# A change to a kernel

A Trainium2 kernel in raw Bass. Each change is traced through the code before it is run; then its result is given, and at the end why.

## The inputs

From the reference program:

~~~python
D_MODEL = 1024
BATCH = 1
SEQ = 256
DEPTH = 2
HY_WIDTH = D_MODEL // 4
HY_GROUPS = 4
ATT_WIDTH = D_MODEL // 2
ATT_HEADS = 4
ATT_HEAD_DIM = ATT_WIDTH // (2 * ATT_HEADS)
POOL_WINDOWS = (2, 4, 8, 16)
POOL_WIDTH = D_MODEL - HY_WIDTH - ATT_WIDTH
POOL_GROUP = POOL_WIDTH // len(POOL_WINDOWS)
IN_WIDTH = 3 * HY_WIDTH + 3 * ATT_WIDTH + POOL_WIDTH
ROPE_THETA = 500000.0
ROPE_DIM = ATT_HEAD_DIM // 4
Q_BLOCK = 128
HY_EMB = 33
HY_BANDS = (HY_EMB - 1) // 2
HY_FILTER_HIDDEN = 64
HY_DECAY_TARGET = 1e-2
HY_FAST_DECAY = 0.3
HY_SLOW_DECAY = 1.5
HY_SHIFT = 0.0
N_GROUPS = 4
EXPERTS_PER_GROUP = 4
N_EXPERTS = N_GROUPS * EXPERTS_PER_GROUP
TOP_K_IN_GROUP = 2
D_EXPERT = 256
PLE_DIM = 256
LN_EPS = 1e-5
RMS_EPS = 1e-5
DN_ALPHA = (2 * DEPTH) ** 0.25
DN_BETA = (8 * DEPTH) ** -0.25
MEM_LEN = 256
N_MIXERS = 2
N_LAYERS_A = (DEPTH + 1) // 2
N_LAYERS_B = DEPTH // 2
MEM_HEADS = 4
MEM_HEAD_DIM = 128
MEM_W = MEM_HEADS * MEM_HEAD_DIM
CHUNK = 128
A_WIDTH = D_MODEL
def setup_inputs(seed=0):
    out = dict(first_inputs(seed))
    for name, value in second_inputs(seed + 1).items():
        if name != "x":
            out[name + "_2"] = value
    return out
def setup_inputs(seed=0):
    import zlib
    import numpy as np
    out = dict(_drawn_inputs(seed))
    spreads = {}
    factors = {'moe_bgf': 3.57,
     'ple_bg': 3.264,
     'mem_norm_g_2': 2.699,
     'mem_qn_g_2': 3.821,
     'mem_kn_g_2': 4.442,
     'b_q_norm_g_2': 5.398,
     'b_qn_g_2': 4.496,
     'b_kn_g_2': 5.039,
     'moe_b_expert_2': 5.022}
    for name, (base, spread) in spreads.items():
        noise = np.random.default_rng([zlib.crc32(name.encode()), seed]).standard_normal(out[name].shape)
        drawn = base * np.exp(spread * noise) if base else spread * noise
        out[name] = jnp.asarray(drawn.astype(out[name].dtype))
    for name, factor in factors.items():
        out[name] = (out[name] * factor).astype(out[name].dtype)
    return out
~~~

## The kernel

This version passes the check below. Parts that the changes do not touch are left out, as marked.

~~~python
from contextlib import ExitStack
import concourse.bass as bass
from concourse import mybir
F32 = mybir.dt.float32
F32R = mybir.dt.float32r
I32 = mybir.dt.int32
ALU = mybir.AluOpType
ACT = mybir.ActivationFunctionType
X_AXIS = mybir.AxisListType.X
P = 128
T = 256
TB = T // P
D = 1024
DC = D // P
DEPTH = 2
UNIT = 2048
RING = 4
PARTS = 3
TURN = 12
# ... lines 20 to 32 left out
    def tick(self, key):
        self.n += self.step
        self.values[key] = self.n
        return self.sem, self.step
    def at(self, key):
        return self.sem, self.values.get(key, self.step)
class LoopSignal:
    def __init__(self, sem, values):
        self.sem, self.values, self.n = sem, values, 0
    def tick(self, key):
        self.n += 1
        self.values[key] = self.n
        self.values["per pass"] = max(self.n, self.values.get("per pass", 1))
# ... lines 46 to 51 stand in the diff
    def slot(self):
        return self.unit % RING
    def part(self):
        return self.unit % PARTS
    def landed(self):
        return (self.turns * (TURN // RING) + (self.unit // RING + 1)) * 32
    def count(self, ahead):
        return self.turns * TURN + (self.unit + ahead)
    def early(self, ahead):
        return type(self.turns) is int and self.turns == 0 and self.unit + ahead <= 0
# ... lines 62 to 64 left out
    def go(self, ins):
        self.n += 1
        ins.then_inc(self.sem, 1)
    def sync(self):
        self.eng.wait_ge(self.sem, self.n)
    def do(self, ins):
        self.go(ins)
        self.sync()
# ... lines 73 to 75 left out
    def go(self, ins):
        self.n += 1
        self.values["per pass"] = max(self.n, self.values.get("per pass", 1))
        ins.then_inc(self.sem, 1)
    def sync(self):
        self.eng.wait_ge(self.sem, self.p * self.values.get("per pass", 1) + self.n)
    def do(self, ins):
        self.go(ins)
        self.sync()
def strips_of(n, w=512):
    return [(a, min(w, n - a)) for a in range(0, n, w)]
LINEARS = {
# ... lines 88 to 91 left out
def program(nc, A, seen):
    ctx = ExitStack()
    with ctx:
# ... lines 95 to 107 left out
        def sb(name, shape, at, dt=F32, base=[0]):
# ... lines 109 to 123 left out
        WH = sb("w_hi", [P, PARTS, UNIT], region(PARTS * UNIT * 4), F32R)
        WL = sb("w_lo", [P, PARTS, UNIT], region(PARTS * UNIT * 4), F32R)
# ... lines 126 to 133 left out
        TH = sb("t_hi", [P, 12, T], th_at, F32R)
# ... lines 135 to 149 left out
        KEY = small.take("key", [P, 2])
        JP = small.take("jp", [P, 2])
# ... lines 152 to 160 left out
        at = [0]
# ... lines 162 to 165 left out
        IDENT, LOWER, ONES, IOTA, UPPER1, CMASK = (const(P) for _ in range(6))
# ... lines 167 to 218 left out
        HH, HL = (z.take(n, [P, TB, D], F32R) for n in ("tok_hi", "tok_lo"))
        XH, XL = (z.take(n, [P, DC, P], F32R) for n in ("xs_hi", "xs_lo"))
        YH, YL = (z.take(n, [P, D], F32R) for n in ("ys_hi", "ys_lo"))
        ST, SP = z.take("sel_t", [P, T], F32R), z.take("sel", [P, TB, P], F32R)
        PKROW = z.take("key_row", [P, T])
        DG = z.take("key_diag", [P, TB, P])
        RW, RWH, RWL = z.take("rw", [P, DC, 36]), z.take("rw_hi", [P, DC, 36], F32R), z.take("rw_lo", [P, DC, 36], F32R)
        AH, AL = (z.take(n, [P, 2, P], F32R) for n in ("act_hi", "act_lo"))
        SIL, GLU = z.take("silu", [P, 256]), z.take("glu", [P, 256])
        ZR = z.take("zeros", [P, P], F32R)
        GS = z.take("gate_sel", [P, 8])
        GH, GL = (z.take(n, [P, TB, 8], F32R) for n in ("gate_hi", "gate_lo"))
# ... lines 231 to 238 left out
        BK = [ctx.enter_context(nc.psum_tensor(f"bank{i}", [P, 512], F32)) for i in range(8)]
        raw_in = [sem(f"raw_in{i}") for i in range(RING)]
        hi_done = sem("hi_done")
        split_done = sem("split_done")
        unit_used = sem("unit_used")
# ... lines 244 to 251 left out
        small_ready = signal("small_ready")
        scores_ready, negmax_ready, probs_ready = signal("scores_ready"), signal("negmax_ready"), signal("probs_ready")
        weights_ready, pturned, at_ready = signal("weights_ready"), signal("pturned"), signal("at_ready")
        heads_ready, heads_taken = signal("heads_ready"), signal("heads_taken")
        dve_ready = signal("dve_ready")
        act_ready = signal("act_ready")
        pool_ready = signal("pool_ready")
        class MoeSignals:
# ... lines 260 to 266 stand in the diff
        moe_signals = [MoeSignals(L) for L in range(4)]
        chain_sem = {n: sem(f"chain_{n}") for n in ("dve", "act", "pool", "pe")}
        for n in chain_sem:
            seen.setdefault(n, {})
        EPG = [4, 4, 8, 8]
        NR = [20, 20, 36, 36]
# ... lines 273 to 280 left out
        def linear_shape(key):
            chunks, n, w = LINEARS[key.rstrip("01")]
            per_unit = 2 if w == 1024 else 4
            return chunks, strips_of(n, w), per_unit
        block = ctx.enter_context(nc.Block())
        @block.sync
        def _(sp):
            s = Stream()
            def load(dst_src):
                if not s.early(1 - RING):
                    sp.wait_ge(split_done, s.count(1 - RING))
                for dst, src in dst_src:
                    sp.dma_start(dst, src).then_inc(raw_in[s.slot()], 16)
                s.unit += 1
            def load_linear(key):
                chunks, strips, per_unit = linear_shape(key)
                w = DRAM_W[key]
                for n0, width in strips:
                    for c0 in range(0, chunks, per_unit):
# ... lines 300 to 303 left out
            def load_pass(L, group):
                w1, w3, w2 = MOE_W[L]
                def up(e, half):
                    dst = RAW[:, s.slot(), :].rearrange("p (k m n) -> p k m n", k=4, m=2)
                    load([(dst[:, :, m, :], w[bass.ds(group * EPG[L] + e, 1), half * 512:half * 512 + 512, :]
                           .rearrange("a (k p) n -> p (a k) n", p=P)) for m, w in enumerate((w1, w3))])
                def down(e):
                    dst = RAW[:, s.slot(), :].rearrange("p (k n) -> p k n", k=2)
                    src = w2[bass.ds(group * EPG[L] + e, 1), :, :].rearrange("a (k p) n -> p (a k) n", p=P)
                    load([(dst[:, k:k + 1, :], src[:, k:k + 1, :]) for k in range(2)])
                for e in range(EPG[L]):
                    up(e, 0)
                    up(e, 1)
                    if e:
                        down(e - 1)
                down(EPG[L] - 1)
            def load_experts(L):
                turns = EPG[L] * 3 // TURN
                start, unit = s.turns, s.unit
# ... lines 323 to 325 left out
                with sp.Fori(1, passes) as p:
                    group = sp.value_load(TAB[0:1, bass.ds(p + 1, 1)], min_val=0, max_val=3)
                    s.unit, s.turns = unit, start + p * turns
                    load_pass(L, group)
                s.unit, s.turns = unit, sp.snap(start + passes * turns)
# ... lines 331 to 345 left out
        def _(pool):
            ch = Chain(pool, chain_sem["pool"])
# ... lines 348 to 387 left out
            def hyena(L):
# ... lines 389 to 422 left out
                pool.nop().then_inc(*pool_ready.tick(("conv", L)))
# ... lines 424 to 464 left out
        def _(pe):
# ... lines 466 to 471 left out
            def three(out, ah, al, bh, bl, start, stop, loose=False):
                pe.matmul(out, ah, bh, start=start, stop=False, skip_group_check=loose)
                pe.matmul(out, ah, bl, start=False, stop=False, skip_group_check=loose)
                return pe.matmul(out, al, bh, start=False, stop=stop, skip_group_check=loose)
# ... lines 476 to 487 left out
            def linear(key, th=TH, tl_=TL):
                chunks, strips, per_unit = linear_shape(key)
                for i, (n0, width) in enumerate(strips):
# ... lines 491 to 494 left out
                    for c0 in range(0, chunks, per_unit):
                        pe.wait_ge(split_done, s.count(1))
                        for c in range(per_unit):
                            for (tb, j), b in banks.items():
                                w = min(width, 512)
                                a = c * width + j * 512
                                ins = three(BK[b][:, 0:w], th[:, c0 + c, tb * P:(tb + 1) * P],
                                            tl_[:, c0 + c, tb * P:(tb + 1) * P], WH[:, s.part(), a:a + w],
                                            WL[:, s.part(), a:a + w], c0 + c == 0, c0 + c == chunks - 1)
                        ins.then_inc(unit_used, 1)
                        s.unit += 1
                    for (tb, j), b in banks.items():
                        owner[b] = (evac_d if tb else evac_a).at((key, i))
            def attention(key, rounds, score, value):
# ... lines 509 to 516 left out
                for r, (qb, kbs, heads, step, probs, at_) in enumerate(rounds):
# ... lines 518 to 521 left out
                    for h in range(heads):
                        for kb in range(kbs):
                            n = h * kbs + kb
                            ins = pe.transpose(BK[4 + n // 4][:, (n % 4) * P:(n % 4) * P + P],
                                               probs[:, h * step, kb * P:(kb + 1) * P], IDENT)
# ... lines 527 to 537 left out
            def experts(L):
                m = moe_signals[L]
                E = EPG[L]
                turns = E * 3 // TURN
                pe.wait_ge(*dve_ready.at(("rw", L)))
                claim(6, 7)
                for tb in range(TB):
                    for c in range(DC):
                        t_ = slice(tb * P, tb * P + P)
                        ins = three(BK[6][:, tb * 64:tb * 64 + NR[L]], TH[:, c, t_], TL[:, c, t_],
                                    RWH[:, c, 0:NR[L]], RWL[:, c, 0:NR[L]], c == 0, c == DC - 1)
                ins.then_inc(*small_ready.tick(("logits", L)))
# ... lines 550 to 555 left out
                pe.matmul(R[:, 8:12], ONES, OH4[:, 1, :], start=False, stop=True)\
                    .then_inc(*small_ready.tick(("ranks", L)))
# ... lines 558 to 560 left out
                ins.then_inc(*small_ready.tick(("keyrow", L)))
                if L < DEPTH:
                    pe.wait_ge(*params_in["p"].at(L))
                    turn(("p", L), PT, 2, [])
                    linear(f"ple_g{L}")
                    pe.wait_ge(*turn_lo.at((("p", L), 0)))
                    linear(f"ple_p{L}", PTH, PTL)
# ... lines 568 to 607 stand in the diff
                        for f in range(2):
                            for half in range(2):
                                a = f * 1024 + half * 512
                                ins = three(BK[4 + half][:, :], AH[:, f, :], AL[:, f, :], WH[:, s.part(), a:a + 512],
                                            WL[:, s.part(), a:a + 512], e == 0 and f == 0, e == E - 1 and f == 1,
# ... lines 613 to 636 stand in the diff
            for L in range(DEPTH):
                turn(("h", L), X, DC, [dve_ready.at("ln0" if L == 0 else ("ln2", 0))])
                pe.wait_ge(*turn_lo.at((("h", L), 3)))
                linear(f"w_in{L}")
                turn(("qk", L), U[:, :, 768:1792], 8, [dve_ready.at(("rope", L))], low=False)
                pe.wait_ge(*turn_hi.at((("qk", L), 3)))
                rounds = [(qb, 2, 2, 2, PA, ATA) for qb in range(TB) for _ in range(2)]
                def score(r, i, out):
                    qb, h, c = r // 2, 2 * (r % 2) + i // 2, i % 2
                    part = slice(64 * c, 64 * c + 64)
                    return pe.matmul(out, QKT[part, h, qb * P:(qb + 1) * P], QKT[part, 4 + h, :], start=True, stop=True)
# ... lines 648 to 652 left out
                for g in range(4):
# ... lines 654 to 659 left out
                    if g % 2:
                        ins.then_inc(*small_ready.tick(("pool", L, g // 2)))
                        owner[b] = act_ready.at(("pool", L, g // 2))
                for q in range(2):
                    pe.wait_ge(*act_ready.at(("pool", L, q)))
# ... lines 665 to 669 left out
                ins.then_inc(*small_ready.tick(("pool2", L)))
# ... lines 671 to 673 left out
                pe.matmul(BK[7][0:64, 0:T], FW1[:, :], ZT[:, :], start=True, stop=True)\
                    .then_inc(*small_ready.tick(("f1", L)))
                pe.wait_ge(*act_ready.at(("sin1", L)))
                pe.matmul(BK[7][0:64, T:2 * T], FW2[:, :], H1[:, :], start=True, stop=True)\
                    .then_inc(*small_ready.tick(("f2", L)))
                pe.wait_ge(*act_ready.at(("sin2", L)))
# ... lines 680 to 682 left out
                ins.then_inc(*small_ready.tick(("f3", L)))
                owner[4] = owner[5] = dve_ready.at(("filt", L))
                pe.wait_ge(*act_ready.at(("fsq", L)))
# ... lines 686 to 689 left out
                ins.then_inc(*small_ready.tick(("energy", L)))
# ... lines 691 to 697 left out
                b0, b1 = slice(0, P), slice(P, 2 * P)
# ... lines 699 to 702 left out
                spectrum(BK[6][:, 0:HY], DC2, b0, fsum).then_inc(*small_ready.tick(("kspec", L)))
# ... lines 704 to 710 left out
                spectrum(BK[2][:, HY:2 * HY], DS_, b1, vv).then_inc(*small_ready.tick(("vspec", L)))
# ... lines 712 to 718 left out
                ins.then_inc(*small_ready.tick(("conv", L)))
# ... lines 720 to 740 left out
            for g in range(2):
# ... lines 742 to 744 left out
                ins.then_inc(*small_ready.tick(("ws", g)))
# ... lines 746 to 751 left out
            for g in range(8):
# ... lines 753 to 757 left out
                if g % 2:
                    ins.then_inc(*small_ready.tick(("spatial", g // 2)))
# ... lines 760 to 780 left out
            for what, src, rot in (("q", lambda h: QQ[:, :, 192 * h:192 * h + P], lambda h: QQ[:, :, 192 * h + P:192 * h + 192]),
                                   ("k", lambda h: KV[:, :, 256 * h:256 * h + P], lambda h: KRP[:, :, 64 * h:64 * h + 64])):
                for h2 in range(4):
                    for part, f in (("n", src), ("r", rot)):
# ... lines 785 to 792 left out
                        ins.then_inc(*turned.tick((what, part, h2)))
# ... lines 794 to 811 left out
        def _(act):
            s = Stream()
            ch = Chain(act, chain_sem["act"])
            def split(width=UNIT):
                act.wait_ge(raw_in[s.slot()], s.landed())
                if not s.early(1 - PARTS):
                    act.wait_ge(unit_used, s.count(1 - PARTS))
                act.activation(WH[:, s.part(), 0:width], RAW[:, s.slot(), 0:width], ACT.Copy).then_inc(hi_done, 1)
                s.unit += 1
            def turn(key, chunks, dst, free=None):
                if free is not None:
                    act.wait_ge(*free)
                for g in range(chunks // 2):
                    act.wait_ge(*turned.at((key, g)))
                    act.activation(dst[:, 2 * g:2 * g + 2, :],
                                   BK[4 + g % 2][:, :].rearrange("p (c t) -> p c t", c=2), ACT.Copy)\
                       .then_inc(*turn_hi.tick((key, g)))
            def linear(key, evac):
                chunks, strips, per_unit = linear_shape(key)
                ends = []
                def ahead(i):
                    for _ in range(chunks // per_unit):
                        split(per_unit * strips[i][1])
                    ends.append(s.count(0))
                ahead(0)
                for i, (n0, width) in enumerate(strips):
                    if i + 1 < len(strips):
                        ahead(i + 1)
                    act.wait_ge(unit_used, ends[i])
# ... lines 841 to 845 left out
            def copy_to(dst):
                return lambda n0, w, bank: act.activation(dst[:, 0, n0:n0 + w], bank[:, 0:w], ACT.Copy)
            def root(key, n):
                act.wait_ge(*dve_ready.at(("var", key)))
                act.activation(RT[:, 0:n], RS[:, 0:n], ACT.Sqrt).then_inc(*act_ready.tick(("root", key)))
            def attention(key, rounds, scale):
                for r, (qb, kbs, heads, step, probs, at_) in enumerate(rounds):
# ... lines 853 to 855 left out
                    for i in range(4):
# ... lines 857 to 859 left out
                        ch.go(ins)
                    ch.sync()
                    act.nop().then_inc(*probs_ready.tick((key, r)))
# ... lines 863 to 866 left out
                    for b in range((n + 3) // 4):
                        k = min(4, n - 4 * b)
                        ch.go(act.activation(at_[:, 4 * b:4 * b + k, :],
                                             BK[4 + b][:, 0:k * P].rearrange("p (c t) -> p c t", t=P), ACT.Copy))
                    ch.sync()
                    act.nop().then_inc(*at_ready.tick((key, r)))
            def experts(L):
                m = moe_signals[L]
                E = EPG[L]
                turns = E * 3 // TURN
# ... lines 877 to 879 left out
                act.activation(RWH[:, :, 0:NR[L]], RW[:, :, 0:NR[L]], ACT.Copy).then_inc(*act_ready.tick(("rwh", L)))
                act.activation(HH[:, :, :], src[:, :, :], ACT.Copy).then_inc(*act_ready.tick(("hh", L)))
                turn(("h1", L), DC, TH)
                act.wait_ge(*dve_ready.at(("diffs", L)))
                act.activation(r1[:, :, 0:4], r2[:, :, 0:4], ACT.Exp).then_inc(*act_ready.tick(("exp4", L)))
                act.wait_ge(*dve_ready.at(("diff2", L)))
                act.activation(v[1][:, :], v[0][:, :], ACT.Exp).then_inc(*act_ready.tick(("exp2", L)))
                if L < DEPTH:
                    turn(("p", L), 2, PTH)
                    def sig(n0, w, bank):
                        act.wait_ge(*evac_d.at((f"ple_g{L}", n0 // 512)))
                        ch.do(act.activation(SG[:, 0, n0:n0 + w], SG[:, 0, n0:n0 + w], ACT.Sigmoid))
                        return act.activation(SG[:, 1, n0:n0 + w], SG[:, 1, n0:n0 + w], ACT.Sigmoid)
                    linear(f"ple_g{L}", sig)
                    linear(f"ple_p{L}", lambda n0, w, bank: act.activation(Y[:, 0, n0:n0 + w], bank[:, 0:w], ACT.Copy))
# ... lines 895 to 928 stand in the diff
                linear(f"w_in{L}", copy_to(U))
                act.wait_ge(*evac_d.at((f"w_in{L}", 4)))
                turn(("qk", L), 8, QKT)
                act.wait_ge(*dve_ready.at(("lamd", L)))
                act.activation(LAM[:, 2:4], LAM[:, 0:2], ACT.Exp).then_inc(*act_ready.tick(("lam", L)))
                attention(("att", L), [(qb, 2, 2, 2, PA, ATA) for qb in range(TB) for _ in range(2)], 64 ** -0.5)
                for q in range(2):
                    act.wait_ge(*small_ready.at(("pool", L, q)))
                    act.activation(YPT[:, 2 * q:2 * q + 2, :], BK[4 + q][0:64, :].rearrange("p (c t) -> p c t", c=2),
                                   ACT.Copy).then_inc(*act_ready.tick(("pool", L, q)))
                for i, h in ((1, H1), (2, H2)):
                    act.wait_ge(*dve_ready.at((f"arg{i}", L)))
                    act.activation(h[:, :], ARG[:, :], ACT.Sin, scale=6.2831845).then_inc(*act_ready.tick((f"sin{i}", L)))
                act.wait_ge(*dve_ready.at(("filt", L)))
                act.activation(YF[:, :, :].rearrange("p (a b) c -> p a (b c)", a=2), FF[:, :, :], ACT.Square)\
                    .then_inc(*act_ready.tick(("fsq", L)))
                act.wait_ge(*dve_ready.at(("energy", L)))
                act.activation(PA[:, 0, :], PA[:, 0, :], ACT.Sqrt).then_inc(*act_ready.tick(("energy", L)))
                for qb in range(TB):
                    root(("subln", L, qb), 4)
                turn(("cat", L), 8, TH)
# ... lines 950 to 954 left out
            turn("mem", DC, TH)
# ... lines 956 to 958 left out
            for g in range(2):
                act.wait_ge(*turned.at(("mk", g)))
                act.activation(MKT[:, 2 * g:2 * g + 2, :], BK[4 + g][:, :].rearrange("p (c t) -> p c t", c=2), ACT.Copy)\
                   .then_inc(*turn_hi.tick(("mk", g)))
            root(("n1", 2), 2)
            def mem_attention(L, qt, probs, at_):
                root(("qm", L), 8)
                for g in range(2):
                    act.wait_ge(*turned.at((("qm", L), g)))
                    act.activation(qt[:, 2 * g:2 * g + 2, :], BK[4 + g][:, :].rearrange("p (c t) -> p c t", c=2),
                                   ACT.Copy, scale=MEMG[:, L - 2:L - 1]).then_inc(*turn_hi.tick((("qm", L), g)))
                attention(("mem", L), [(qb, 2, 4, 1, probs, at_) for qb in range(TB)], P ** -0.5)
            turn(("n1", 2), DC, TH)
            def gelu(n0, w, bank):
                f = ACT.Gelu if n0 < 2 * D else ACT.Copy
                other = BK[BK.index(bank) + 1]
                ch.do(act.activation(UV[:, 0, n0:n0 + w], bank[:, 0:w], f))
# ... lines 976 to 979 left out
            turn(("cat", 2), 12, TH)
# ... lines 981 to 984 left out
            turn(("n1", 3), DC, TH)
            linear("b_in", copy_to(ZB))
            root("bq", 4)
            turn("cq", 4, TH)
            linear("q_up", copy_to(QQ))
            turn("ckv", 2, TH)
# ... lines 991 to 993 left out
            ch.do(act.activation(TRIG[:, 0:2, :, :], TRIG[:, 2:4, :, :], ACT.Sin, scale=6.2831845))
            act.nop().then_inc(*act_ready.tick("trig"))
# ... lines 996 to 998 left out
            for what, dn, dr in (("q", QTN, QTR), ("k", KTN, KTR)):
                for h2 in range(4):
                    for part, dst, rowsn in (("n", dn, P), ("r", dr, 64)):
                        act.wait_ge(*turned.at((what, part, h2)))
                        act.activation(dst[0:rowsn, 2 * h2:2 * h2 + 2, :],
                                       BK[4 + n % 2][0:rowsn, :].rearrange("p (c t) -> p c t", c=2), ACT.Copy)\
                           .then_inc(*turn_hi.tick((what, part, h2)))
# ... lines 1006 to 1012 left out
        def _(dve):
            s = Stream()
            ch = Chain(dve, chain_sem["dve"])
            go, do, sync = ch.go, ch.do, ch.sync
            def done(key):
                sync()
                dve.nop().then_inc(*dve_ready.tick(key))
            def bc(ap, shape):
                return ap.to_broadcast(shape)
            def split(width=UNIT):
                dve.wait_ge(hi_done, s.count(1))
                dve.tensor_tensor(WL[:, s.part(), 0:width], RAW[:, s.slot(), 0:width],
                                  WH[:, s.part(), 0:width].bitcast(F32), ALU.subtract).then_inc(split_done, 1)
                s.unit += 1
# ... lines 1027 to 1033 left out
            def linear(key, evac):
                chunks, strips, per_unit = linear_shape(key)
# ... lines 1036 to 1041 left out
                for i, (n0, width) in enumerate(strips):
                    if i + 1 < len(strips):
                        ahead(i + 1)
                    dve.wait_ge(unit_used, ends[i])
# ... lines 1046 to 1068 left out
            def finish_root(key, n, gain=1.0):
                dve.nop().then_inc(*dve_ready.tick(("var", key)))
                dve.wait_ge(*act_ready.at(("root", key)))
# ... lines 1072 to 1074 left out
            def layer_norm(key, buf, eps, rows_key, width=D, at=0):
# ... lines 1076 to 1079 left out
                for tb in range(TB):
                    go(dve.tensor_scalar(buf[:, tb, at:at + width], buf[:, tb, at:at + width], MV[:, tb, 0:1],
                                         RS[:, tb:tb + 1], ALU.subtract, ALU.mult))
# ... lines 1083 to 1096 left out
            def attention(key, rounds, scale, cat, col, diff=False, causal=False):
# ... lines 1098 to 1110 left out
                for r, (qb, kbs, heads, step, probs, at_) in enumerate(rounds):
# ... lines 1112 to 1126 left out
                    dve.nop().then_inc(*weights_ready.tick((key, r)))
# ... lines 1128 to 1141 left out
            def first_best(score, n, pri, out, m, t):
                full = [P, TB, n]
                do(dve.tensor_reduce(m, score, X_AXIS, ALU.max))
                do(dve.tensor_tensor(t, score, bc(m.unsqueeze(2), full), ALU.is_equal))
                do(dve.tensor_tensor(t, t, bc(pri.unsqueeze(1), full), ALU.mult))
                do(dve.tensor_reduce(v[11][:, :], t, X_AXIS, ALU.max))
                do(dve.tensor_tensor(out, t, bc(v[11][:, :].unsqueeze(2), full), ALU.is_equal))
            def experts(L):
                m = moe_signals[L]
# ... lines 1151 to 1157 stand in the diff
                done(("rw", L))
                dve.wait_ge(*act_ready.at(("hh", L)))
                do(dve.tensor_tensor(HL[:, :, :], src[:, :, :], HH[:, :, :].bitcast(F32), ALU.subtract))
                turn(("h1", L), DC, TH, TL)
                dve.wait_ge(*small_ready.at(("logits", L)))
                full = [P, TB, E]
# ... lines 1164 to 1168 left out
                done(("onehot", L))
                do(dve.tensor_tensor(r2[:, :, 0:4], LG[:, :, 0:4], bc(V[2].unsqueeze(2), [P, TB, 4]), ALU.subtract))
                done(("diffs", L))
                for tb in range(TB):
                    go(dve.tensor_tensor(r3[:, tb, 0:4 * E].rearrange("p (g e) -> p g e", g=4),
                                         LG[:, tb, 4:4 + 4 * E].rearrange("p (g e) -> p g e", g=4),
                                         bc(OH4[:, tb, :].unsqueeze(2), [P, 4, E]), ALU.mult))
                sync()
                for tb in range(TB):
                    go(dve.tensor_reduce(FS[:, tb, 0:E], r3[:, tb, 0:4 * E].rearrange("p (g e) -> p e g", g=4), X_AXIS, ALU.add))
                sync()
                pri = PRI4 if E == 4 else PRI8
                dve.wait_ge(*act_ready.at(("exp4", L)))
                do(dve.tensor_reduce(V[4], r1[:, :, 0:4], X_AXIS, ALU.add))
                first_best(FS[:, :, 0:E], E, pri, OH1[:, :, 0:E], V[2], r4[:, :, 0:E])
                do(dve.scalar_tensor_tensor(FS[:, :, 0:E], OH1[:, :, 0:E], -1e30, FS[:, :, 0:E], ALU.mult, ALU.add))
                first_best(FS[:, :, 0:E], E, pri, OH2[:, :, 0:E], V[3], r4[:, :, 0:E])
                do(dve.tensor_tensor(V[0], V[3], V[2], ALU.subtract))
                done(("diff2", L))
                do(dve.reciprocal(V[4], V[4]))
                dve.wait_ge(*act_ready.at(("exp2", L)))
# ... lines 1190 to 1193 left out
                do(dve.tensor_tensor(OH1[:, :, 0:E], OH1[:, :, 0:E], bc(V[5].unsqueeze(2), full), ALU.mult))
                do(dve.tensor_tensor(OH2[:, :, 0:E], OH2[:, :, 0:E], bc(V[6].unsqueeze(2), full), ALU.mult))
                if E < 8:
                    do(dve.memset(FS[:, :, E:8], 0.0))
                do(dve.tensor_tensor(FS[:, :, 0:E], OH1[:, :, 0:E], OH2[:, :, 0:E], ALU.add))
                do(dve.tensor_copy(GH[:, :, :], FS[:, :, :]))
                do(dve.tensor_tensor(GL[:, :, :], FS[:, :, :], GH[:, :, :].bitcast(F32), ALU.subtract))
                dve.wait_ge(*small_ready.at(("ranks", L)))
# ... lines 1202 to 1210 left out
                do(dve.tensor_tensor(KEY[:, :], V[7], V[10], ALU.add))
                for tb in range(TB):
                    go(dve.tensor_scalar(DG[:, tb, :], IDENT, KEY[:, tb:tb + 1], None, ALU.mult))
                done(("diag", L))
                do(dve.tensor_copy(JP[:, 0:1], PCOL))
# ... lines 1216 to 1222 left out
                dve.wait_ge(*small_ready.at(("keyrow", L)))
                do(dve.tensor_copy(PKROW[:, :], BK[6][:, 0:T]))
                done(("table", L))
                if L < DEPTH:
# ... lines 1227 to 1235 left out
                    done(("ple_b", L))
                    linear(f"ple_p{L}", copy_to(Y))
                    dve.wait_ge(*evac_a.at((f"ple_p{L}", 0)))
                    dve.wait_ge(*evac_d.at((f"ple_p{L}", 0)))
                    for tb in range(TB):
                        go(dve.tensor_tensor(Y[:, tb, :], Y[:, tb, :], SG[:, tb, :], ALU.mult))
                    sync()
                    for tb in range(TB):
                        go(dve.scalar_tensor_tensor(X[:, tb, :], X[:, tb, :], ALPHA, Y[:, tb, :], ALU.mult, ALU.add))
# ... lines 1245 to 1291 stand in the diff
                        go(dve.tensor_tensor(X[:, tb, a], X[:, tb, a], BK[2 * tb + half][:, :], ALU.add))
                done(("moe_out", L))
            dve.wait_ge(*x_in.at("x"))
            layer_norm("ln0", X, LN_EPS, "ln0")
            done("ln0")
            for L in range(DEPTH):
                lam_init = (0.2, 0.8 - 0.6 * 0.7408182206817179)[L]
                turn(("h", L), DC, TH, TL)
# ... lines 1300 to 1302 left out
                for tb in range(TB):
# ... lines 1304 to 1311 left out
                    go(dve.tensor_tensor(x1, t[0], t[1], ALU.subtract))
                    do(dve.tensor_tensor(x2, t[2], t[3], ALU.add))
                done(("rope", L))
# ... lines 1315 to 1318 left out
                done(("lamd", L))
                dve.wait_ge(*act_ready.at(("lam", L)))
                do(dve.tensor_tensor(LAM[:, 4:5], LAM[:, 3:4], LAM[:, 2:3], ALU.subtract))
# ... lines 1322 to 1324 left out
                dve.wait_ge(*small_ready.at(("pool2", L)))
# ... lines 1326 to 1330 left out
                done(("pool", L))
                for i, (cb, cf) in ((1, (0, 1)), (2, (2, 3))):
                    dve.wait_ge(*small_ready.at((f"f{i}", L)))
# ... lines 1334 to 1338 left out
                    do(dve.tensor_tensor(ARG[:, :], ARG[:, :], FR[:, :], ALU.subtract))
                    done((f"arg{i}", L))
                dve.wait_ge(*small_ready.at(("f3", L)))
                dve.wait_ge(*params_in["hy2"].at(L))
                for tb in range(TB):
                    for half in range(2):
                        a = slice(half * HY, (half + 1) * HY)
# ... lines 1346 to 1348 left out
                done(("filt", L))
                dve.wait_ge(*small_ready.at(("energy", L)))
                do(dve.tensor_scalar(PA[:, 0, :], BK[0][:, 0:HY], 1e-6, None, ALU.add))
                do(dve.tensor_tensor(PA[:, 0, :], PA[:, 0, :], BK[0][:, HY:2 * HY], ALU.add))
                done(("energy", L))
                go(dve.tensor_tensor(PA[:, 1:3, :], FF[:, :, 0:HY], FF[:, :, HY:2 * HY], ALU.add))
                do(dve.tensor_tensor(FF[:, :, HY:2 * HY], FF[:, :, 0:HY], FF[:, :, HY:2 * HY], ALU.subtract))
                dve.wait_ge(*act_ready.at(("energy", L)))
# ... lines 1357 to 1360 left out
                dve.wait_ge(*small_ready.at(("kspec", L)))
# ... lines 1362 to 1367 left out
                dve.wait_ge(*small_ready.at(("vspec", L)))
# ... lines 1369 to 1381 left out
                dve.wait_ge(*small_ready.at(("conv", L)))
# ... lines 1383 to 1436 left out
            for g in range(2):
                dve.wait_ge(*small_ready.at(("ws", g)))
# ... lines 1439 to 1445 left out
            for q in range(4):
                dve.wait_ge(*small_ready.at(("spatial", q)))
# ... lines 1448 to 1536 left out
            dve.wait_ge(*act_ready.at("trig"))
# ... lines 1538 to 1629 left out
~~~

## The check

Each version is built for the chip and then run in the instruction-level simulator with its race detector on. The run must end, and the outputs must be finite and agree with the reference within bounds. A version can fail by a data race, a semaphore race, a deadlock, NaN or inf, wrong values, a read of memory that it has not written, or a refusal by the build. The simulator fills memory that was never written with NaN and refuses most reads of bytes that still belong to an earlier tile.

## Change 1, to the kernel above

~~~diff
--- before.py
+++ after.py
@@ -46,6 +46,8 @@
         return self.sem, 1
     def at(self, p, key):
         return self.sem, p * self.values.get("per pass", 1) + self.values.get(key, 1)
+    def enter(self):
+        self.n = 0
 class Stream:
     def __init__(self):
         self.unit, self.turns = 0, 0
@@ -260,7 +262,8 @@
             def __init__(self, L):
                 def ls(n):
                     return LoopSignal(sem(f"m{L}_{n}"), seen.setdefault(f"m{L}_{n}", {}))
-                self.sel, self.gathered, self.xh, self.xl = ls("sel"), ls("gathered"), ls("xh"), ls("xl")
+                self.sel, self.gather_a, self.xh_a, self.xl_a, self.gs = ls("sel"), ls("gather_a"), ls("xh_a"), ls("xl_a"), ls("gs")
+                self.gather_b, self.xh_b, self.xl_b = ls("gather_b"), ls("xh_b"), ls("xl_b")
                 self.silu, self.glu, self.at, self.ah, self.al = ls("silu"), ls("glu"), ls("at"), ls("ah"), ls("al")
                 self.yh, self.yl, self.scattered = ls("yh"), ls("yl"), ls("scattered")
                 self.chain, self.chain_values = sem(f"m{L}_chain"), seen.setdefault(f"m{L}_chain", {})
@@ -568,40 +571,57 @@
                 claim(0, 1, 2, 3, 4, 5, 6, 7)
                 pe.wait_ge(*dve_ready.at(("table", L)))
                 passes = pe.value_load(TAB[0:1, 0:1], min_val=4, max_val=5)
-                for b in range(4):
-                    pe.matmul(BK[b][:, :], ZR[:, :], TH[:, 0:2, :].rearrange("p a b -> p (a b)"), start=True, stop=True)
+                for b in range(6):
+                    ins = pe.matmul(BK[b][:, :], ZR[:, :], TH[:, 0:2, :].rearrange("p a b -> p (a b)"), start=True, stop=True)
+                ins.then_inc(*small_ready.tick(("cleared", L)))
+                def gather(q, chunks):
+                    for c in chunks:
+                        a = (4 * q + c) * P
+                        o = BK[6 + q][:, c * P:(c + 1) * P]
+                        for tb in range(TB):
+                            pe.matmul(o, HH[:, tb, a:a + P], SP[:, tb, :], start=tb == 0, stop=False)
+                            ins = pe.matmul(o, HL[:, tb, a:a + P], SP[:, tb, :], start=False, stop=tb == 1)
+                    return ins
+                def gather_gates():
+                    for tb in range(TB):
+                        pe.matmul(BK[7][:, 256:264], SP[:, tb, :], GH[:, tb, :], start=tb == 0, stop=False)
+                        ins = pe.matmul(BK[7][:, 256:264], SP[:, tb, :], GL[:, tb, :], start=False, stop=tb == 1)
+                    return ins
+                def scatter():
+                    for tb in range(TB):
+                        for half in range(2):
+                            for y in (YH, YL):
+                                ins = pe.matmul(BK[2 * tb + half][:, :], ST[:, tb * P:(tb + 1) * P],
+                                                y[:, half * 512:half * 512 + 512], start=False, stop=False,
+                                                skip_group_check=True)
+                    return ins
+                pe.wait_ge(*m.sel.at(0, "sel"))
+                gather_gates()
+                gather(0, range(4)).then_inc(*m.gather_a.tick(0))
+                m.gather_a.enter()
                 start, unit = s.turns, s.unit
                 with pe.Fori(0, passes) as p:
                     s.unit, s.turns = unit, start + p * turns
-                    pe.wait_ge(*m.sel.at(p, "sel"))
-                    for q in range(2):
-                        for c in range(4):
-                            a = (4 * q + c) * P
-                            o = BK[6 + q][:, c * P:(c + 1) * P]
-                            for tb in range(TB):
-                                pe.matmul(o, HH[:, tb, a:a + P], SP[:, tb, :], start=tb == 0, stop=False)
-                                ins = pe.matmul(o, HL[:, tb, a:a + P], SP[:, tb, :], start=False, stop=tb == 1)
-                        if q == 0:
-                            ins.then_inc(*m.gathered.tick(0))
-                    for tb in range(TB):
-                        pe.matmul(BK[4][:, 0:8], SP[:, tb, :], GH[:, tb, :], start=tb == 0, stop=False)
-                        ins = pe.matmul(BK[4][:, 0:8], SP[:, tb, :], GL[:, tb, :], start=False, stop=tb == 1)
-                    ins.then_inc(*m.gathered.tick(1))
-                    def up(e):
-                        for half in range(2):
-                            pe.wait_ge(split_done, s.count(1))
-                            if half == 0:
-                                if e == 0:
-                                    pe.wait_ge(*m.xl.at(p, 1))
-                                else:
-                                    pe.wait_ge(*m.glu.at(p, e - 1))
-                            for k in range(4):
-                                c = half * 4 + k
-                                ins = three(BK[6][:, :], XH[:, c, :], XL[:, c, :],
-                                            WH[:, s.part(), k * 512:k * 512 + 512],
-                                            WL[:, s.part(), k * 512:k * 512 + 512], c == 0, c == 7)
-                            ins.then_inc(unit_used, 1)
-                            s.unit += 1
+                    pe.wait_ge(*m.gs.at(p, 0))
+                    gather(1, range(4)).then_inc(*m.gather_b.tick(0))
+                    def up(e, half):
+                        pe.wait_ge(split_done, s.count(1))
+                        if e == 0:
+                            pe.wait_ge(*(m.xl_b if half else m.xl_a).at(p, 0))
+                        for k in range(4):
+                            c = half * 4 + k
+                            ins = three(BK[6 + e % 2][:, :], XH[:, c, :], XL[:, c, :],
+                                        WH[:, s.part(), k * 512:k * 512 + 512],
+                                        WL[:, s.part(), k * 512:k * 512 + 512], c == 0, c == 7)
+                        ins.then_inc(unit_used, 1)
+                        s.unit += 1
+                    def turn_glu(e):
+                        pe.wait_ge(*m.glu.at(p, e))
+                        for f in range(2):
+                            ins = pe.transpose(BK[6 + e % 2][:, f * P:(f + 1) * P], GLU[:, f * P:(f + 1) * P], IDENT)
+                        if e == E - 1:
+                            ins = gather_gates()
+                        ins.then_inc(*m.at.tick(e))
                     def down(e):
                         pe.wait_ge(split_done, s.count(1))
                         pe.wait_ge(*m.al.at(p, e))
@@ -613,24 +633,23 @@
                                             True)
                         ins.then_inc(unit_used, 1)
                         s.unit += 1
-                    for e in range(E):
-                        up(e)
-                        if e:
-                            down(e - 1)
-                        pe.wait_ge(*m.glu.at(p, e))
-                        for f in range(2):
-                            ins = pe.transpose(BK[7][:, f * P:(f + 1) * P], GLU[:, f * P:(f + 1) * P], IDENT)
-                        ins.then_inc(*m.at.tick(e))
+                    up(0, 0)
+                    up(0, 1)
+                    pe.wait_ge(*m.yl.at(p, 1))
+                    scatter().then_inc(*m.scattered.tick(0))
+                    for e in range(1, E):
+                        up(e, 0)
+                        turn_glu(e - 1)
+                        up(e, 1)
+                        down(e - 1)
+                    pe.wait_ge(*m.sel.at(p + 1, "sel"))
+                    gather(0, range(2))
+                    turn_glu(E - 1)
+                    gather(0, range(2, 4)).then_inc(*m.gather_a.tick(0))
                     down(E - 1)
-                    pe.wait_ge(*m.yl.at(p, 1))
-                    for tb in range(TB):
-                        for half in range(2):
-                            for y in (YH, YL):
-                                ins = pe.matmul(BK[2 * tb + half][:, :], ST[:, tb * P:(tb + 1) * P],
-                                                y[:, half * 512:half * 512 + 512], start=False, stop=False,
-                                                skip_group_check=True)
-                    ins.then_inc(*m.scattered.tick(0))
                 s.unit, s.turns = unit, pe.snap(start + passes * turns)
+                pe.wait_ge(*dve_ready.at(("yl", L)))
+                scatter().then_inc(*small_ready.tick(("moe", L)))
                 for b in range(8):
                     owner[b] = dve_ready.at(("moe_out", L))
             pe.wait_ge(*consts_in.at("consts"))
@@ -895,34 +914,39 @@
                 act.wait_ge(*dve_ready.at(("table", L)))
                 passes = act.value_load(TAB[0:1, 0:1], min_val=4, max_val=5)
                 start, unit = s.turns, s.unit
+                def evac_x(q, gathered, done, p):
+                    act.wait_ge(*gathered.at(p, 0))
+                    act.activation(XH[:, 4 * q:4 * q + 4, :], BK[6 + q][:, :].rearrange("p (c t) -> p c t", t=P),
+                                   ACT.Copy).then_inc(*done.tick(0))
+                evac_x(0, m.gather_a, m.xh_a, 0)
+                m.xh_a.enter()
+                act.wait_ge(*small_ready.at(("cleared", L)))
                 with act.Fori(0, passes) as p:
                     s.unit, s.turns = unit, start + p * turns
                     split()
-                    split()
-                    for q in range(2):
-                        act.wait_ge(*m.gathered.at(p, q))
-                        act.activation(XH[:, 4 * q:4 * q + 4, :], BK[6 + q][:, :].rearrange("p (c t) -> p c t", t=P),
-                                       ACT.Copy).then_inc(*m.xh.tick(q))
-                    split()
-                    for e in range(E):
-                        act.wait_ge(unit_used, s.count(-1))
-                        act.activation(SIL[:, :], BK[6][:, 0:256], ACT.Silu).then_inc(*m.silu.tick(e))
-                        if e + 1 < E:
-                            split()
-                        act.wait_ge(*m.at.at(p, e))
-                        act.activation(AH[:, :, :], BK[7][:, 0:256].rearrange("p (c t) -> p c t", t=P), ACT.Copy)\
-                           .then_inc(*m.ah.tick(e))
-                        if e + 1 < E:
-                            split()
-                            if e + 2 < E:
-                                split()
-                        else:
-                            split()
-                    act.wait_ge(unit_used, s.count(0))
+                    act.wait_ge(unit_used, start * TURN + p * turns * TURN + unit)
                     for half in range(2):
                         act.activation(YH[:, half * 512:half * 512 + 512], BK[4 + half][:, :], ACT.Copy)\
                            .then_inc(*m.yh.tick(half))
+                    evac_x(1, m.gather_b, m.xh_b, p)
+                    split()
+                    for e in range(E):
+                        split()
+                        act.wait_ge(unit_used, s.count(-1 if e == 0 else -2))
+                        act.activation(SIL[:, :], BK[6 + e % 2][:, 0:256], ACT.Silu).then_inc(*m.silu.tick(e))
+                        if e + 1 < E:
+                            split()
+                            split()
+                        act.wait_ge(*m.at.at(p, e))
+                        act.activation(AH[:, :, :], BK[6 + e % 2][:, 0:256].rearrange("p (c t) -> p c t", t=P),
+                                       ACT.Copy).then_inc(*m.ah.tick(e))
+                    act.wait_ge(*m.scattered.at(p, 0))
+                    evac_x(0, m.gather_a, m.xh_a, p + 1)
                 s.unit, s.turns = unit, act.snap(start + passes * turns)
+                act.wait_ge(unit_used, s.count(0))
+                for half in range(2):
+                    act.activation(YH[:, half * 512:half * 512 + 512], BK[4 + half][:, :], ACT.Copy)\
+                       .then_inc(*act_ready.tick(("yh", L, half)))
             root("ln0", 2)
             for L in range(DEPTH):
                 turn(("h", L), DC, TH)
@@ -1151,7 +1175,8 @@
                 E = EPG[L]
                 turns = E * 3 // TURN
                 src = X if L < DEPTH else Y
-                do(dve.memset(ZR[:, :].bitcast(F32), 0.0))
+                go(dve.memset(ZR[:, :].bitcast(F32), 0.0))
+                do(dve.memset(ST[:, :].bitcast(F32), 0.0))
                 dve.wait_ge(*params_in["route"].at(L))
                 dve.wait_ge(*act_ready.at(("rwh", L)))
                 do(dve.tensor_tensor(RWL[:, :, 0:NR[L]], RW[:, :, 0:NR[L]], RWH[:, :, 0:NR[L]].bitcast(F32), ALU.subtract))
@@ -1245,47 +1270,62 @@
                     sync()
                 passes = dve.value_load(TAB[0:1, 0:1], min_val=4, max_val=5)
                 start, unit = s.turns, s.unit
+                def select(c):
+                    for tb in range(TB):
+                        c.go(dve.tensor_scalar(SP[:, tb, :], IOTA, KEY[:, tb:tb + 1], None, ALU.is_equal))
+                    c.sync()
+                    dve.nop().then_inc(*m.sel.tick("sel"))
+                    c.do(dve.tensor_scalar(KEY[:, :], KEY[:, :], -128.0, None, ALU.add))
+                def low_x(q, high, done, p):
+                    dve.wait_ge(*high.at(p, 0))
+                    dve.tensor_tensor(XL[:, 4 * q:4 * q + 4, :], BK[6 + q][:, :].rearrange("p (c t) -> p c t", t=P),
+                                      XH[:, 4 * q:4 * q + 4, :].bitcast(F32), ALU.subtract).then_inc(*done.tick(0))
+                select(ch)
+                dve.wait_ge(*m.gather_a.at(0, 0))
+                dve.tensor_copy(GS[:, :], BK[7][:, 256:264]).then_inc(*m.gs.tick(0))
+                low_x(0, m.xh_a, m.xl_a, 0)
+                for signal_ in (m.sel, m.gs, m.xl_a):
+                    signal_.enter()
                 with dve.Fori(0, passes) as p:
                     s.unit, s.turns = unit, start + p * turns
                     lc = LoopChain(dve, m.chain, p, m.chain_values)
-                    for tb in range(TB):
-                        lc.go(dve.tensor_scalar(SP[:, tb, :], IOTA, KEY[:, tb:tb + 1], None, ALU.is_equal))
-                    lc.do(dve.tensor_scalar(ST[:, :], PKROW[:, :], JP[:, 0:1], None, ALU.is_equal))
-                    dve.nop().then_inc(*m.sel.tick("sel"))
-                    lc.go(dve.tensor_scalar(KEY[:, :], KEY[:, :], -128.0, None, ALU.add))
-                    lc.do(dve.tensor_scalar(JP[:, 0:1], JP[:, 0:1], 128.0, None, ALU.add))
                     split()
-                    split()
-                    for q in range(2):
-                        dve.wait_ge(*m.xh.at(p, q))
-                        if q == 1:
-                            lc.go(dve.tensor_copy(GS[:, :], BK[4][:, 0:8]))
-                            lc.sync()
-                        dve.tensor_tensor(XL[:, 4 * q:4 * q + 4, :], BK[6 + q][:, :].rearrange("p (c t) -> p c t", t=P),
-                                          XH[:, 4 * q:4 * q + 4, :].bitcast(F32), ALU.subtract).then_inc(*m.xl.tick(q))
-                    split()
-                    for e in range(E):
-                        dve.wait_ge(*m.silu.at(p, e))
-                        dve.scalar_tensor_tensor(GLU[:, :], SIL[:, :], GS[:, e:e + 1], BK[6][:, 256:512],
-                                                 ALU.mult, ALU.mult).then_inc(*m.glu.tick(e))
-                        if e + 1 < E:
-                            split()
-                        dve.wait_ge(*m.ah.at(p, e))
-                        dve.tensor_tensor(AL[:, :, :], BK[7][:, 0:256].rearrange("p (c t) -> p c t", t=P),
-                                          AH[:, :, :].bitcast(F32), ALU.subtract).then_inc(*m.al.tick(e))
-                        if e + 1 < E:
-                            split()
-                            if e + 2 < E:
-                                split()
-                        else:
-                            split()
                     for half in range(2):
                         dve.wait_ge(*m.yh.at(p, half))
                         a = slice(half * 512, half * 512 + 512)
                         dve.tensor_tensor(YL[:, a], BK[4 + half][:, :], YH[:, a].bitcast(F32), ALU.subtract)\
                            .then_inc(*m.yl.tick(half))
-                    dve.wait_ge(*m.scattered.at(p, 0))
+                    low_x(1, m.xh_b, m.xl_b, p)
+                    split()
+                    for e in range(E):
+                        split()
+                        dve.wait_ge(*m.silu.at(p, e))
+                        if e == 0:
+                            dve.wait_ge(*m.gs.at(p, 0))
+                        dve.scalar_tensor_tensor(GLU[:, :], SIL[:, :], GS[:, e:e + 1], BK[6 + e % 2][:, 256:512],
+                                                 ALU.mult, ALU.mult).then_inc(*m.glu.tick(e))
+                        if e + 1 < E:
+                            split()
+                            split()
+                        else:
+                            dve.wait_ge(*m.at.at(p, e))
+                            dve.tensor_copy(GS[:, :], BK[7][:, 256:264]).then_inc(*m.gs.tick(0))
+                        dve.wait_ge(*m.ah.at(p, e))
+                        dve.tensor_tensor(AL[:, :, :], BK[6 + e % 2][:, 0:256].rearrange("p (c t) -> p c t", t=P),
+                                          AH[:, :, :].bitcast(F32), ALU.subtract).then_inc(*m.al.tick(e))
+                        if e == 0:
+                            dve.wait_ge(*m.scattered.at(p, 0))
+                            lc.go(dve.tensor_scalar(ST[:, :], PKROW[:, :], JP[:, 0:1], None, ALU.is_equal))
+                            select(lc)
+                            lc.do(dve.tensor_scalar(JP[:, 0:1], JP[:, 0:1], 128.0, None, ALU.add))
+                    low_x(0, m.xh_a, m.xl_a, p + 1)
                 s.unit, s.turns = unit, dve.snap(start + passes * turns)
+                for half in range(2):
+                    dve.wait_ge(*act_ready.at(("yh", L, half)))
+                    a = slice(half * 512, half * 512 + 512)
+                    go(dve.tensor_tensor(YL[:, a], BK[4 + half][:, :], YH[:, a].bitcast(F32), ALU.subtract))
+                done(("yl", L))
+                dve.wait_ge(*small_ready.at(("moe", L)))
                 for tb in range(TB):
                     for half in range(2):
                         a = slice(half * 512, half * 512 + 512)
~~~

### Trace

1. The hunks in diff order.
- `LoopSignal.enter` sets `n` back to 0 and leaves `values`.
- `MoeSignals`: `gathered/xh/xl` become `gather_a/xh_a/xl_a`, `gather_b/xh_b/xl_b` and `gs`. That is four more semaphores per L, 16 in all.
- PE: banks 0 to 5 are cleared. A prologue gathers gates into BK7[256:264] and chunks 0-3 into BK6. Expert banks alternate as `6 + e % 2`. The scatter is delayed by one pass, and a final scatter follows the loop.
- ACT: YH evacuation moves to the start of the pass, XH evacuation is split in two, and a final YH follows the loop.
- DVE: a memset of ST is added, `select` runs one pass ahead, and GS is copied from BK7. XL is split, YL moves to the start of the pass, and a final YL and `moe` wait are added.

2. Do the rotated signals count correctly? `at` is `p * per pass + values[key]`. For `sel`, the prologue tick makes 1, `enter` resets `n`, and the loop tick gives value 1 with per pass 1. `m.sel.at(p + 1, "sel")` is p+2. During pass 0 the semaphore goes from 1 to 2, so the wait at 2 is met by pass 0's `select`. In the last of 4 passes the wait is 5, and prologue plus four ticks is 5. `gather_a`, `xh_a` and `xl_a` count alike. `gs.at(p, 0)` is p+1, met by the prologue for p=0 and by the previous pass's tick later. `yl.at(p, 1)` is 2p+2 and `scattered.at(p, 0)` is p+1. All agree.

3. Does unit order still match? The loads run up(0,0), up(0,1), then up(e,0), up(e,1), down(e-1), then down(E-1). PE consumes in that order. ACT with E=4: one split, another split, then at e=0 a third; `s.count(-1)` is 2, which is up(0,1). Two more make 5, and e=1 makes 6; `count(-2)` is 4, which is up(1,1). At e=2 there are 9 splits and the wait is 7, up(2,1). At e=3 there are 12 and the wait is 10, up(3,1). DVE also splits 12.

4. Can the rings deadlock? Splitting unit u needs u-2 units used. Unit 4 needs 2, already met by the silu(0) wait. Unit 7 needs 5, so down(0), so `al(0)`, which DVE gives after `ah(0)` and before its own split 5. Unit 10 needs 8, so down(1), behind `al(1)`. Unit 11 needs 9, up(3,0), which needs only split 8. At the end PE waits for `sel(p+1)`, issued by DVE at e=0 after `scattered`, which PE issued before e=1. `turn_glu(E - 1)` waits for `glu(E-1)`, which waits for nothing later. No cycle appears.

5. Are SP, ST and JP the right generation? DVE rewrites SP after `scattered.at(p, 0)`. `gather(1)` precedes that scatter on PE, and the TensorE page says matmuls complete in program order, so SP's readers are done. ST is written in pass p from JP of pass p and used by the scatter in p+1 or after the loop. In pass 0 ST is zero from `dve.memset(ST...)`. YH and YL then come from BK4 and BK5, which `("cleared", L)` covers, so 0 times finite results. The extra selection after the last pass is never scattered.

6. Are scalar buffers free when rewritten? SIL(e) follows `at(e-1)`, which follows `glu(e-1)`. GLU(e) follows `ah(e-1)`, behind the transposes. AH(e) follows `at(e)`, and down(e-1) precedes that on PE. XH's first half is rewritten after `gather_a`, later on PE than up(E-1,0). YH is rewritten after `scattered(p)`. GS is overwritten after `at(E-1)`, which follows glu(E-1), and its reader at e=0 waits for `gs`. All close.

7. PE writes against PSUM readers. up(0,0) into BK6 waits for `xl_a`. up(1,0) into BK7 follows up(0,1)'s `xl_b` wait. up(2,0) into BK6 follows down(0), which waited for `al(0)`. `gather(0, range(2))` into BK6 follows down(E-2), which waited for `al(E-2)`. `gather(1)` into BK7 follows `gs` and down(E-1)'s `al(E-1)`. down(0) into BK4 and BK5 follows `yl.at(p, 1)`. The open up group of one bank sees transposes only in the other, so no start flag clears its bits.

8. Now reader against reader, bank by bank. silu(e) and glu(e) share a bank, but glu waits for `silu`. AH(e) and AL(e) share one, but AL waits for `ah`. YH and YL are chained by `yh`. The prologue's GS copy is on BK7 while `evac_x(0, ...)` is on BK6. What of the GS copy at e = E-1?

9. E is 4 or 8, so E-1 is 3 or 7, and `6 + e % 2` is 7. ACT runs `act.wait_ge(*m.at.at(p, e))`, then reads `BK[6 + e % 2][:, 0:256]`, which is BK7. DVE, in the `else` branch, runs `dve.wait_ge(*m.at.at(p, e))`, then `dve.tensor_copy(GS[:, :], BK[7][:, 256:264])`. Both are released by the same increment, from the last matmul of `gather_gates()`. The DVE wait for `m.ah.at(p, e)` stands after the copy, not before it, and ACT does not wait for `gs` before AH. Nothing orders the two.

10. Do two reads matter? The columns are disjoint, 0-255 and 256-263, but both lie in the 2 KiB of BK7 on all 128 partitions. The Trainium skill's PSUM page says that two different engines on one bank and quadrant collide, ScalarE read with VectorE read included and disjoint columns included, with wrong data for the readers and no arbitration. ACT has no work between its wait and the read: at e = E-1 its splits are already done. DVE has none either. The overlap therefore comes up in every pass, not on a rare schedule. The removed code had GS come from BK4 while the split halves were in BK6 and BK7, so the sharing is new.

11. Remaining places. The final YH and YL chain through `act_ready`, with one engine in BK5 while the other is in BK4. The final scatter waits for `("yl", L)`, and the sums wait for `("moe", L)`. `lc` counts 5 per pass: ST, two SP, KEY, JP. The aliases of ST's region at the time of the memset are in lines left out.

12. Dataflow, counts and unit order hold. The one fault found is the unordered pair of BK7 reads by ACT and DVE at the last expert of each pass. Deadlock and wrong values have no support. The forecast is a PSUM bank conflict reported by the race detector; what remains open is whether that detector treats two reads of one bank as a conflict.

Verdict before the run: it fails with a data race (chance of passing: 36 in 100).

### Result

The version failed with a data race.

~~~text
PsumBankConflict: PSUM bank conflict (core 0): Activation READ(bank7) and the earlier DVE READ(bank7) both use PSUM bank 7, partitions 0-31, and nothing orders them: the earlier instruction is DVE instruction #303 and engine Activation is only synchronized with DVE instructions through #302.
Prior Instruction I-9513 : DVE TensorCopy wait:S[m0_at]>=R[DVE_tmp_9508] out=[dt.float32@gate_sel_at101_149_set:[[8, 128], [1, 8]]] in=[dt.float32@bank7_set+256:[[512, 128], [1, 8]]]  update:S[m0_gs]++1
Current Instruction I-7307 : ACT Activation wait:S[m0_at]>=R[Activation_tmp_7304] out=[dt.float32r@act_hi_at96_144_set:[[256, 128], [1, 256]]] in=[dt.float32@bank7_set:[[512, 128], [1, 256]], 0, 1, 0] func=ActivationFunctionType.Copy  update:S[m0_ah]++1
~~~

## Trying a fix

Steps 8 to 10 found this fault. The message matches: DVE #303 is the `GS` TensorCopy of `bank7_set+256`, I-7307 is ACT's `AH` read, both wait on `m0_at`, and ACT knows DVE only through #302. The repair makes DVE's copy wait for `ah`, as its `AL` read already does.

~~~diff
--- before.py
+++ after.py
@@ -1310,4 +1310,5 @@
                         else:
                             dve.wait_ge(*m.at.at(p, e))
+                            dve.wait_ge(*m.ah.at(p, e))
                             dve.tensor_copy(GS[:, :], BK[7][:, 256:264]).then_inc(*m.gs.tick(0))
                         dve.wait_ge(*m.ah.at(p, e))
~~~

The copy now starts after ACT's read of BK7 completes. ACT's `AH` needs only `at`, so no wait cycle arises, and no count changes. ACT next reads BK6, and BK7 again only after `gather_b`, which PE issues behind `gs` and `al`. The prologue copy is already separate from ACT's BK6 read. The remaining risk is a hidden fault in later layers, for example an alias of `ST` in left-out lines at its new memset. Chance of passing: 77 in 100.

The patched version passed the check.

The run confirms that waiting for `ah` before the `GS` copy removes the conflict, and that no second fault shows, the feared alias of `ST` included; the patched version was not run on a chip. It cures the fault. It gives up only the overlap of the `GS` copy with ACT's `AH` read at the last expert. The later `ah` wait is redundant there. No other printed place needs mending.

## Why change 1 failed

The Trainium skill's PSUM page decides the case: two different engines may not use one bank and quadrant at once, reads against reads and disjoint columns included. Before the change, DVE took `GS` from `BK[4][:, 0:8]`, while ACT's neighbouring reads were in BK6 and BK7. A chip would be harmed: the page reports `PSUM_COLLISION`, status 1004, and colliding reads that mostly return wrong data (this kernel on a chip: not run).

The trace in hindsight. The verdict was right, and by the real cause. Step 9 decided it, by finding one increment behind both reads and the `ah` wait on the wrong side of the copy; step 10 supplied the rule. Recounted, the `unit_used` waits 2, 4, 7 and 10 before ACT's `SIL`, the 12 units, the p+2 value for `sel`, the 5 chain ticks and the 16 added semaphores hold.

The doubt left in step 12 is settled: the detector does treat two reads of one bank as a conflict. The patched version differs only in one DVE wait, and its pass agrees with the closures in steps 2 to 8. Step 11 left the aliases of ST's region at its memset to lines not printed; the patched version keeps that memset and passes.

To carry over. When a change packs a second small result into a PSUM bank that another engine also evacuates, check that something orders every two accesses of different engines to the same bank and 32-partition quadrant. Two readers released by one semaphore increment are not ordered, and disjoint columns or read-only access do not make them safe. Either one engine waits for the other, or the results go to different banks or quadrants.
